# A change to a kernel

A Trainium2 kernel in raw Bass. Each change is traced through the code before it is run; then its result is given, and at the end why.

## The inputs

From the reference program:

~~~python
D_MODEL = 1024
BATCH = 1
SEQ = 512
DEPTH = 2
DEC_BATCH = 8
DEC_SEQ = 4
PAST_LEN = 4096
PAGE_SIZE = 128
N_MIXERS = 2
N_LRU = (DEPTH + 1) // 2
N_GDN = DEPTH // 2
CONV_W = 4
LRU_WIDTH = D_MODEL
LRU_BLOCKS = 4
LRU_BW = LRU_WIDTH // LRU_BLOCKS
LRU_C = 8.0
GDN_HEADS = 8
GDN_DK = 128
GDN_DV = 128
GDN_QK = GDN_HEADS * GDN_DK
GDN_VW = GDN_HEADS * GDN_DV
GDN_CONV_DIM = 2 * GDN_QK + GDN_VW
GDN_IN_DIM = GDN_CONV_DIM + GDN_VW + 2 * GDN_HEADS
GDN_CHUNK = 64
MEM_LEN = 256
XA_HEADS = 4
XA_HD = D_MODEL // XA_HEADS
D_FF = 3 * D_MODEL
N_EXPERTS = 8
TOP_K = 2
D_FF_EXPERT = D_FF // 2
DN_ALPHA = (2 * DEPTH) ** 0.25
DN_BETA = (8 * DEPTH) ** -0.25
LN_EPS = 1e-5
RMS_EPS = 1e-6
kernel_name = "hybrid_rglru_gdn_memxattn_decode_step"
~~~

The reference program's inputs, by name, type and shape:

~~~text
x_prompt: float32 [1, 512, 1024]
x_sample: float32 [8, 4, 1024]
mem_prompt: float32 [1, 256, 1024]
state_lru_h: float32 [1, 8, 1024]
state_lru_conv: float32 [1, 8, 3, 1024]
state_gdn_s: float32 [1, 8, 8, 128, 128]
state_gdn_conv: float32 [1, 8, 3, 3072]
cache_mem_k: float32 [2, 8, 256, 4, 256]
cache_mem_v: float32 [2, 8, 256, 4, 256]
ln_g: float32 [2, 3, 1024]
ln_b: float32 [2, 3, 1024]
xa_wq: float32 [2, 1024, 1024]
xa_wk: float32 [2, 1024, 1024]
xa_wv: float32 [2, 1024, 1024]
xa_wo: float32 [2, 1024, 1024]
lru_w_in: float32 [1, 1024, 2048]
lru_conv_w: float32 [1, 4, 1024]
lru_conv_b: float32 [1, 1024]
lru_gate_w: float32 [1, 4, 256, 512]
lru_gate_b: float32 [1, 4, 512]
lru_lambda: float32 [1, 1024]
lru_w_out: float32 [1, 1024, 1024]
gdn_w_in: float32 [1, 1024, 4112]
gdn_conv_w: float32 [1, 4, 3072]
gdn_a_log: float32 [1, 8]
gdn_dt_bias: float32 [1, 8]
gdn_norm_g: float32 [1, 128]
gdn_w_out: float32 [1, 1024, 1024]
ffn_w_gu: float32 [1, 1024, 6144]
ffn_w_down: float32 [1, 3072, 1024]
moe_router: float32 [1, 1024, 8]
moe_w_gu: float32 [1, 8, 1024, 3072]
moe_w_down: float32 [1, 8, 1536, 1024]
~~~

## The kernel

This version passes the check below. Parts that the changes do not touch are left out, as marked.

~~~python
import concourse.bass as bass
from concourse import mybir
from contextlib import ExitStack
P = 128
D, KT = 1024, 8
TP, NB, TS = 512, 8, 4
NS = NB * TS
T = TP + NS
HT = T // 2
CW, HIST = 4, 3
EXTP = HIST + TP
SEG = HIST + TS
# ... lines 13 to 16 left out
GH, C, NC = 8, 128, 4
NT = NC + 1
NE, FF, FT = 8, 1536, 12
HALVES = 2
# ... lines 21 to 28 stand in the diff
WIDE = 4
SPLITS = 4
TBANK = (5, 6, 7, 0, 1, 2, 3, 5, 6, 7)
EARLY = 3
BLK = 4
ALPHA = float((2 * NL) ** 0.25)
LRU_C = 8.0
RAW, SPLIT, PIECES = 4, 2, 4
RING, PAIRS = 3, NB
# ... lines 38 to 43 stand in the diff
    _in[_r % 2] += _n
    _out += _n
    IN_BY.append(_in[_r % 2])
    OUT_BY.append(_out)
_COLS = [("lcw", 8 * 4), ("lcb", 8), ("lgb", 16), ("lam", 8), ("h0", 64), ("lhist", 192),
         ("lng", 48), ("lnb", 48), ("gcw", 96), ("ng", 1), ("router", 64), ("wba", 128),
# ... lines 50 to 55 left out
_TABS = [("ident", 128), ("ones", 128), ("mincl", 128), ("levels", LEVELS * 128), ("smincl", 32), ("smask", NB)]
# ... lines 57 to 80 left out
    start, before = chain.base + chain.k, chain.total
# ... lines 82 to 95 left out
def trunk(nc, I, O):
    F, R = mybir.dt.float32, mybir.dt.float32r
    ALU, ACT, AX = mybir.AluOpType, mybir.ActivationFunctionType, mybir.AxisListType
    MUL, ADD, SUB = ALU.mult, ALU.add, ALU.subtract
    ds = bass.ds
    with ExitStack() as ctx:
# ... lines 102 to 108 left out
        flat = lambda v: v.rearrange("p a b -> p (a b)")
# ... lines 110 to 122 left out
        lnsq = sb("lnsq", [P, 2, T])
        lnr = sb("lnr", [P, T])
        ps = ctx.enter_context(nc.psum_tensor("ps", [P, 8, 512], F))
# ... lines 126 to 130 left out
        rows_y = nc.dram_tensor("rows_y", (ROWS, D), F, kind="Internal").ap()
# ... lines 132 to 146 left out
        def pc(name, a=0, b=None):
            lo, hi = PO[name]
            return par[:, lo + a:(hi if b is None else lo + b)]
# ... lines 150 to 152 left out
        ident, ones = tc("ident"), tc("ones")
# ... lines 154 to 163 left out
        ld_x, ld_par, ld_tab = sem("ld_x"), sem("ld_par"), sem("ld_tab")
# ... lines 165 to 187 left out
        r_pe, r_act, r_dve = sem("r_pe"), sem("r_act"), sem("r_dve")
# ... lines 189 to 195 left out
        m_sent, m_in, m_x, m_xe = sem("m_sent"), [sem("m_in0"), sem("m_in1")], sem("m_x"), sem("m_xe")
# ... lines 197 to 199 left out
        m_sum, SUM = lru_dve, 6 * BLK
# ... lines 201 to 204 left out
        m_silu, m_h, m_yt, m_tr, m_ye, m_out = (sem("m_silu"), sem("m_h"), sem("m_yt"), sem("m_tr"),
                                                sem("m_ye"), sem("m_out"))
        c_in_y, c_stat, c_rstd, c_norm, c_tr, c_ev = ([sem(f"c_in_y{t}") for t in range(NT)], sem("c_stat"),
                                                      sem("c_rstd"), sem("c_norm"), sem("c_tr"), sem("c_ev"))
# ... lines 209 to 277 left out
        A_p, A_pt = tk(4, MEM), tk(MT, TP)
        A_own = tk(KT, NB * NS)
        A_diag = A_own.rearrange("p g (b c) -> p g b c", b=NB)
        A_st = flat(A_pt).rearrange("p (a b) -> p a b", b=MEM)
# ... lines 282 to 284 left out
        own = bass.AP(A_own.tensor, A_own.offset, [A_own.ap[0], [NB * NS, KT], [NS + TS, NB], [1, TS]])
        crossed = ps[:, 3, 0:2 * P].rearrange("p (a h t) -> p h a t", a=2, h=XH)
        high, low = (v[:, :, TP:T].rearrange("p (h a) t -> p h a t", a=2) for v in (xh, xl))
# ... lines 288 to 290 left out
        R_i = tk(NT, 8).bitcast(mybir.dt.uint32)
        R_f, R_w, R_g, R_o, R_row = tk(NT, 8), tk(NT, 2), tk(NT, NE), tk(NT, NE), tk(T)
        R_over = tk(1).bitcast(mybir.dt.int32)
        R_sel, R_cum, R_sl, R_tmp = tk(NT + 1, 8), tk(NT + 1, 8), tk(NT, 8), tk(NT, 8)
# ... lines 295 to 298 left out
        R_at = tk(2, NT)
        R_slot = tk(2, NT).bitcast(mybir.dt.uint32)
        M_tri = tk(P)
        C_st, C_mv, C_rs, C_nb = tk(NT, 12), tk(NT, 2), tk(NT, 1), tk(NT, 1)
        M_half, M_sum, M_hf = tk(2, CMAX), tk(2, CMAX), tk(2, CMAX)
        tk(-(M_hf.offset - work[:, :].offset) % 8)
        M_x1 = tk(2 * KT * CMAX)
        M_hs = tk(2 * FT * CMAX)
# ... lines 307 to 312 stand in the diff
                return (moe_x0, moe_x1)[r % 2][:, 0:2 * KT * c].rearrange("p (k a c) -> p k a c", a=2, c=c)
            return (flat(x), M_x1)[r % 2][:, 0:KT * c].rearrange("p (k c) -> p k c", c=c)
        def hidden_of(r):
            c = CAPS[r]
            if r < WIDE:
# ... lines 318 to 320 left out
        T_x, M_in, M_y = tk(NT, D), [tk(2, D), tk(2, D)], tk(2, D)
        M_s, M_yt = tk(2, CMAX), tk(2, CMAX)
        tk = carve(moe_x, 2 * KT * T)
        Y_in = [(tk(D), tk(D)) for _ in range(NC)] + [(M_in[0][:, 0, :], M_in[0][:, 1, :])]
# ... lines 325 to 337 left out
        tk = carve(flat(x), KT * T)
# ... lines 339 to 345 left out
        G_spread = flat(G_t)
        spread = [G_spread[:, i * NB * NS:(i + 1) * NB * NS].rearrange("p (b c) -> p b c", b=NB) for i in range(2)]
        own_s = [bass.AP(v.tensor, v.offset, [v.ap[0], [NS + TS, NB], [1, TS]]) for v in spread]
        G_strips = [v[:, 0:2, :] for v in G_dt]
        G_sq, G_qg = lnsq[:, 0, :], lnsq[:, 1, :]
        G_ors = lnr
# ... lines 352 to 355 left out
        def _(sp):
            def load(t, offset, shift, lo=0, hi=RAW):
                for j in range(lo, hi):
# ... lines 359 to 362 left out
                    sp.dma_start(raw[:, j:j + 1, :, :], I["weights"][ds(t * RAW + (j + shift), 1)].rearrange(
# ... lines 364 to 370 left out
            def cache(l):
                for i in range(RING, PAIRS):
                    sp.wait_ge(c_used, PAIRS * l + i - RING + 1)
                    sp.dma_start(A_ring[i % RING], I["cache"][l, 2 * i:2 * i + 2].rearrange("i p c -> p i c")).then_inc(
# ... lines 375 to 377 left out
            sp.dma_start(x[:, :, :], I["xT"]).then_inc(ld_x, 16)
# ... lines 379 to 398 left out
            sp.wait_ge(r_dve, ORDER)
            held = [sp.value_load(R_ki[0:1, r:r + 1], min_val=0, max_val=NE - 1) for r in range(NE)]
            def expert_slot(n):
                r, q = divmod(n, 36)
                j = (S_MOE + n) % RAW
                sp.dma_start(raw[:, j:j + 1, :, :], I["weights"][ds(held[r] * 36 + (W_MOE + q), 1)].rearrange(
# ... lines 405 to 408 left out
            sp.wait_ge(r_dve, COUNTED)
# ... lines 410 to 414 left out
            with sp.Else():
                for n in range(RAW, NE * 36):
                    if n - RAW < WIDE * 36:
# ... lines 418 to 424 left out
        def _(pool):
            nc.gpsimd.memset(flat(lnsq)[:, 0:D], 0.0).then_inc(zeroed, 1)
            pool.wait_ge(ld_tab, 16)
            one_col = tc("ones", 0, 1).to_broadcast((P, KT * P // PIECES))
            def split(t, first, offset):
                for j in range(RAW):
# ... lines 431 to 433 left out
                    for q in range(PIECES):
                        k0, k1 = q * KT // PIECES, (q + 1) * KT // PIECES
                        nc.gpsimd.tensor_tensor(flat(h1[:, k0:k1]), flat(r1[:, k0:k1]), one_col, MUL).then_inc(pool_hi, 1)
                    for q in range(PIECES):
                        k0, k1 = q * KT // PIECES, (q + 1) * KT // PIECES
                        pool.wait_ge(pool_hi, PIECES * t * RAW + (PIECES * (j - offset) + q + 1))
                        low = nc.gpsimd.tensor_tensor(flat(l1[:, k0:k1]), flat(r1[:, k0:k1]), flat(h1[:, k0:k1]).bitcast(F), SUB)
# ... lines 441 to 454 left out
            pool.wait_ge(r_dve, COUNTED)
# ... lines 456 to 458 left out
            with pool.Else():
                pool.wait_ge(zero_st, 16 * ZEROS)
                pool.wait_ge(r_dve, SLOTTED)
                for tt in range(NT):
                    n = P if tt < NC else NS
                    pool.wait_ge(t_h, NT + tt + 1)
                    for m in range(2):
                        nc.gpsimd.indirect_dma_start(
                            out=rows_x, out_offset=bass.IndirectOffsetOnAxis(ap=R_slot[0:n, m, tt:tt + 1], axis=0),
                            in_=T_x[0:n, tt, :], in_offset=None).then_inc(m_sent, 16)
                pool.wait_ge(m_sent, 16 * 2 * NT)
                def fetch(r):
                    c, b = CAPS[r], BASE[r]
                    if r >= 2:
                        pool.wait_ge(m_x, r - 1)
# ... lines 474 to 476 left out
                def hidden_parts(r, f):
                    c, n = CAPS[r], r * FT + f
# ... lines 479 to 482 left out
                    nc.gpsimd.tensor_tensor(own[:, f, 1, :], M_hf[:, f % 2, 0:c], own[:, f, 0, :].bitcast(F), SUB).then_inc(m_hp, 1)
                for r in range(3):
                    fetch(r)
                for f in range(FT - 1):
                    hidden_parts(0, f)
                for r in range(NE):
                    c, b = CAPS[r], BASE[r]
# ... lines 490 to 495 stand in the diff
                        pool.dma_start(rows_y[b + P:b + c, :], M_y[2 * P - c:P, 1, :]).then_inc(m_out, 16)
                    if r + 3 < NE:
                        fetch(r + 3)
# ... lines 499 to 511 stand in the diff
            mm = nc.tensor.matmul
            def lin_steps(slot, direct, par_, i, ah, al, fresh=None, per=6, signals=(ln_xh, ln_xl)):
                pe.wait_ge(w_split, slot + (1 - direct))
                c = 0
# ... lines 516 to 566 left out
            def layer_norm(n):
# ... lines 568 to 575 left out
                for h in range(2):
                    last = mm(ps[:, 6 + h, 0:HT], ones, lnsq[:, 0, h * HT:(h + 1) * HT], start=True, stop=True)
                last.then_inc(ln_sum, 1)
                pe.wait_ge(z_sq, n + 1)
                for h in range(2):
                    last = mm(ps[:, 4 + h, 0:HT], ones, lnsq[:, 1, h * HT:(h + 1) * HT], start=True, stop=True)
# ... lines 582 to 585 left out
            def last_norm(n):
                pe.wait_ge(z_sum, n + 1)
                for h in range(2):
                    last = mm(ps[:, 4 + h, 0:HT], ones, lnsq[:, 0, h * HT:(h + 1) * HT], start=True, stop=True)
                last.then_inc(ln_sum, 1)
                for k in range(KT):
                    pe.wait_ge(ln_sq, k + 1)
                    for h in range(2):
                        last = mm(ps[:, 6 + h, 0:HT], ones, lnsq[:, k % 2, h * HT:(h + 1) * HT],
# ... lines 595 to 880 left out
            def head(h):
# ... lines 882 to 890 left out
                nc.tensor.transpose(ps[0:NS, 7, 320:320 + NS], G_sbl[0:NS, :], ident[0:NS, 0:NS]).then_inc(d_pt, 1)
# ... lines 892 to 966 left out
            for v in range(1, LEVELS):
                last = nc.tensor.transpose(ps[:, 5 + v // 4, (v % 4) * P:(v % 4 + 1) * P], tc("levels", v * P, (v + 1) * P), ident)
# ... lines 969 to 985 left out
            def turn_tokens(lo, hi):
                for i in range(lo, hi):
                    hf, tt = divmod(i, NT)
# ... lines 989 to 991 left out
                    for k in range(4):
                        last = nc.tensor.transpose(ps[0:w, TBANK[i], k * P:(k + 1) * P], x[:, 4 * hf + k, tt * P:tt * P + w], ident)
                    last.then_inc(t_tr, 1)
            for k in range(KT):
                pe.wait_ge(ln_x, KT * 4 + k + 1)
                for tt in range(NT):
                    n = P if tt < NC else NS
                    last = mm(ps[0:n, tt, 0:NE], x[:, k, tt * P:tt * P + n], pc("router", 8 * k, 8 * k + 8),
                              start=(k == 0), stop=(k == KT - 1))
                if k == KT - 1:
                    last.then_inc(r_pe, 1)
# ... lines 1003 to 1005 left out
            pe.wait_ge(r_dve, LOADED)
            turn_tokens(EARLY, EARLY + 4)
            pe.wait_ge(r_act, TRIANGLE)
            pe.wait_ge(r_dve, CHOSEN)
            mm(ps[:, 4, 0:(NT + 1) * 8], M_tri, R_sel.rearrange("p a b -> p (a b)"), start=True, stop=False)
            mm(ps[:, 4, 0:(NT + 1) * 8], ones, R_cum.rearrange("p a b -> p (a b)"), start=False, stop=True).then_inc(r_pe, 1)
            turn_tokens(EARLY + 4, 2 * NT)
            def expert_rows(r):
                c = CAPS[r]
                pe.wait_ge(m_in[r % 2], IN_BY[r])
                if r:
                    pe.wait_ge(m_ye, KT * (r - 1))
                for k in range(KT):
                    o = (k % 2) * CMAX
                    last = nc.tensor.transpose(ps[:, 4 + k // 2, o:o + P], M_in[r % 2][:, 0, k * P:(k + 1) * P], ident)
                    if c > P:
                        last = nc.tensor.transpose(ps[:, 4 + k // 2, o + c - P:o + c], M_in[r % 2][:, 1, k * P:(k + 1) * P], ident)
                last.then_inc(m_x, 1)
            def turn(r, d):
                c = CAPS[r]
                pe.wait_ge(m_yt, KT * r + d + 1)
                if d >= 2:
                    pe.wait_ge(m_ye, KT * r + d - 1)
                elif d == 0 and r + 1 < NE:
                    if r + 1 < WIDE:
                        pe.wait_ge(m_xl, XL + KT // 2 * (r + 2))
                    else:
                        pe.wait_ge(m_xe, KT // 2 * (r + 2))
                last = nc.tensor.transpose(ps[:, 4 + d % 2, 0:P], M_yt[:, d % 2, 0:P], ident)
# ... lines 1035 to 1040 stand in the diff
                pe.wait_ge(m_xe, KT // 2 * (r + 1))
                for q in range(24):
                    slot, g, j = e36 + q, q // 4, q % 4
                    if j % 2 == 0:
                        ge(pe, m_h, (r - WIDE) * FT + g * 2 + (j // 2 - 1))
                    if r == WIDE and q in (0, 2):
# ... lines 1047 to 1049 left out
                        last = mm(ps[:, j // 2, (j % 2) * c:(j % 2 + 1) * c], raw[:, slot % RAW, k, :], own[:, k, :],
                                  start=(k == 0), stop=(k == KT - 1))
                    last.then_inc(w_used, 1)
                    if q == 1 and r == WIDE:
# ... lines 1054 to 1059 stand in the diff
                for q in range(KT * FT):
                    d, f = divmod(q, FT)
                    slot, k = e36 + 24 + q // KT, q % KT
                    if k == 0:
# ... lines 1064 to 1077 left out
            def wide_expert(r):
                own, hid, base = rows_of(r), hidden_of(r), r * 36
                pe.wait_ge(m_xl, XL + KT // 2 * (r + 1))
                for q in range(24):
                    f, j = q // 2, q % 2
                    if j == 0:
                        if r or f >= 2:
                            pe.wait_ge(m_sum, SUM + r * FT + f - 1)
# ... lines 1086 to 1095 left out
                for q in range(KT * FT):
# ... lines 1097 to 1100 left out
                    if q == 0:
                        pe.wait_ge(m_sum, SUM + r * FT + FT - 1)
                    elif f == 0 and d == 2:
                        pe.wait_ge(m_sum, SUM + r * FT + FT)
# ... lines 1105 to 1113 left out
            pe.wait_ge(r_dve, COUNTED)
            over = pe.value_load(R_over[0:1, 0:1], min_val=0, max_val=1)
            with pe.If(over > 0):
                pe.wait_ge(r_dve, GATES)
                for tt in range(NC):
                    nc.tensor.transpose(ps[0:NE, 5, tt * P:(tt + 1) * P], R_gp[:, tt, :], ident)
                nc.tensor.transpose(ps[0:NE, 6, 0:NS], R_gp[0:NS, NC, :], ident[0:NS, 0:NS]).then_inc(r_pe, 1)
                pe.wait_ge(r_row, 2)
                experts(NE, S_MOE, 32, HALVES, 5)
                pe.wait_ge(f_y, KT * (HALVES + NE))
                last_norm(5)
            with pe.Else():
                expert_rows(0)
# ... lines 1127 to 1134 stand in the diff
                        if tt >= 2:
                            pe.wait_ge(c_ev, 2 * (tt - 2) + hf + 1)
                        for k in range(4):
                            last = nc.tensor.transpose(ps[:, b, k * P:k * P + n], T_x[0:n, tt, (4 * hf + k) * P:(4 * hf + k + 1) * P],
                                                       ident[0:n, 0:n])
                        last.then_inc(c_tr, 1)
            pe.end_ifs()
        @nc_block.scalar
        def _(act):
            A = nc.scalar.activation
            s = Serial(act, act_chain)
            act.dma_start(A_mem, I["memT"].rearrange("p (a b) -> p a b", b=MEM)).then_inc(mem_in, 16)
            act.wait_ge(mem_in, 16)
            act.dma_start(tab[:, :], I["tables"]).then_inc(ld_tab, 16)
            act.dma_start(par[:, :], I["params"]).then_inc(ld_par, 16)
            lgw = I["lru_gate"]
# ... lines 1151 to 1164 left out
            act.wait_ge(ld_x, 16)
# ... lines 1166 to 1172 left out
            for i in range(ZEROS):
                n = min(P, ROWS - i * P)
                act.dma_start(rows_x[i * P:i * P + n, :], flat(lnsq)[0:n, 0:D]).then_inc(zero_st, 16)
            act.wait_ge(ld_par, 16)
            act.wait_ge(ld_tab, 16)
            def squares(n):
                act.preload_act_table_set("natural_log_exp_and_others")
                for t in range(KT):
# ... lines 1181 to 1186 left out
                    s(A(lnr[:, :] if t else lnsq[:, 1, :], x[:, t, :], ACT.Square), z_pw, KT * n + t + 1)
            def upper(n, k):
                act.wait_ge(ln_n, n * KT + k + 1)
                s(A(xh[:, k, :], x[:, k, :], ACT.Identity, bias=pc("lnb", n * 8 + k, n * 8 + k + 1),
                    scale=pc("lng", n * 8 + k, n * 8 + k + 1)), ln_xh, n * KT + k + 1)
            def result(n, k):
                act.wait_ge(ln_n, n * KT + k + 1)
                s(A(x[:, k, :], x[:, k, :], ACT.Identity, bias=pc("lnb", n * 8 + k, n * 8 + k + 1),
                    scale=pc("lng", n * 8 + k, n * 8 + k + 1)), ln_x, n * KT + k + 1)
            def layer_norm(n):
                lo, hi = KV1_AT[n] if n in KV1_AT else (0, 0)
                act.wait_ge(ln_sum, n + 1)
                s(A(two(lnsq[:, 0, :]), pair(3), ACT.Square, scale=D ** -0.5), z_mean, n + 1)
# ... lines 1200 to 1202 left out
                s(A(lnr[:, :], lnr[:, :], ACT.Ln, bias=pc("eps5"), scale=1.0 / D))
                s(A(lnr[:, :], lnr[:, :], ACT.Exp, scale=-0.5), ln_std, n + 1)
# ... lines 1205 to 1214 left out
            def last_norm(n):
                act.preload_act_table_set("natural_log_exp_and_others")
                for k in range(KT):
# ... lines 1218 to 1220 left out
                    s(A(lnsq[:, k % 2, :], x[:, k, :], ACT.Square), ln_sq, k + 1)
                act.wait_ge(ln_var, n + KT)
                s(A(two(lnr[:, :]), pair(3), ACT.Ln, bias=pc("eps5"), scale=1.0 / D))
                s(A(lnr[:, :], lnr[:, :], ACT.Exp, scale=-0.5), ln_std, n + 1)
# ... lines 1225 to 1232 left out
            def piece(l, i):
                act.dma_start(A_ring[i], I["cache"][l, 2 * i:2 * i + 2].rearrange("i p c -> p i c")).then_inc(c_in[i], 16)
# ... lines 1235 to 1295 left out
            def sigmoid(b):
                ge(act, lru_dve, 6 * (b - 1) + 6)
                for g in range(4):
                    act.wait_ge(lru_gate_full, 4 * b + g + 1)
                    dst = (L_r, L_i)[g // 2]
# ... lines 1301 to 1384 left out
            def rows(h):
                ge(act, d_at, h)
                for r, dst in enumerate((G_gc, G_be)):
                    act.dma_start(dst, I["scratch"][r, h:h + 1, :].to_broadcast((P, T))).then_inc(d_row, 16)
            def history(h):
                ge(act, d_conv, 3 * (h - 1) + 1)
                act.dma_start(G_hist, I["gdn_hist"][h].rearrange("p (a b) -> p a b", a=3)).then_inc(d_hist, 16)
# ... lines 1392 to 1411 left out
            def state_in(h):
                ge(act, d_sout, 32 * h)
                act.dma_start(G_s0, I["gdn_s0"][h].rearrange("p (a b) -> p a b", a=NB)).then_inc(d_s0, 16)
# ... lines 1415 to 1435 left out
            for r in range(2):
                act.dma_start(I["scratch"][r], B_r[r][0:GH, :]).then_inc(row_st, 16)
# ... lines 1438 to 1523 left out
            act.dma_start(A_mem, I["memT"].rearrange("p (a b) -> p a b", b=MEM)).then_inc(mem_in, 16)
# ... lines 1525 to 1528 left out
            for i in range(RING):
                piece(1, i)
            attention(1)
            act.wait_ge(out_done, 128)
# ... lines 1533 to 1538 stand in the diff
                act.wait_ge(t_tr, i + 1)
                s(A(T_x[0:w, tt, 512 * hf:512 * hf + 512], ps[0:w, TBANK[i], :], ACT.Copy), t_h, i + 1)
            act.wait_ge(r_dve, DIFFERENCE)
            s(A(R_w[:, :, 0:1], R_w[:, :, 0:1], ACT.Exp), r_act, EXPONENT)
            def expert_rows(r):
                c = CAPS[r]
                act.wait_ge(m_x, r + 1)
                own = rows_of(r)
                for i in range(KT // 2):
                    s(A(own[:, 2 * i:2 * i + 2, 0, :] if r < WIDE else own[:, 2 * i:2 * i + 2, :],
                        ps[:, 4 + i, 0:2 * CMAX].rearrange("p (a b) -> p a b", b=CMAX)[:, :, 0:c], ACT.Copy),
                      m_xe, KT // 2 * r + i + 1)
            def evict(r, d):
# ... lines 1552 to 1556 left out
                s(A(M_yt[:, d % 2, 0:CAPS[r]], ps[:, 2 + d % 2, 0:CAPS[r]], ACT.Copy), m_yt, r * KT + d + 1)
            def expert(r):
                c, e12, e36 = CAPS[r], r * FT, S_MOE + r * 36
                for f in range(FT):
                    act.wait_ge(w_used, e36 + 2 * f + 2)
                    ge(act, m_h, e12 - WIDE * FT + f - 1)
# ... lines 1563 to 1567 left out
            def high_weights(n):
                if n < WIDE * 36:
# ... lines 1570 to 1573 left out
            def wide_expert(r):
                c, e12, base = CAPS[r], r * FT, r * 36
                own = hidden_of(r)
                for f in range(FT):
# ... lines 1578 to 1584 left out
                    act.wait_ge(m_sum, SUM + e12 + f + 1)
# ... lines 1586 to 1600 left out
                        s(A(M_half[:, d % 2, 0:c], ps[:, d % 4, c:2 * c], ACT.Copy), m_half, HALF + r * PER + FT + d + 1)
                        d += 1
                    high_weights(base + n + SPLITS)
            act.wait_ge(r_dve, COUNTED)
# ... lines 1605 to 1617 stand in the diff
                    s(A(xh[:, k, :], x[:, k, :], ACT.Copy), ln_xh, KT * (NLN - 2) + k + 1)
                act.wait_ge(r_row, 2)
                act.dma_start(I["scratch"][0], R_row[0:NE, :]).then_inc(row_st, 16)
                act.wait_ge(row_st, 48)
                def gate_row(e, first):
                    if not first:
                        act.wait_ge(f_h, (e + HALVES) * FT)
                    act.dma_start(F_g, I["scratch"][0, ds(e, 1), :].to_broadcast((P, T))).then_inc(g_in, 16)
# ... lines 1626 to 1638 left out
            with act.Else():
# ... lines 1640 to 1643 left out
                for r in range(NE):
                    (wide_expert if r < WIDE else expert)(r)
                act.preload_act_table_set("natural_log_exp_and_others")
                for tt in range(NT):
                    n = P if tt < NC else NS
                    act.wait_ge(c_stat, tt + 1)
                    s(A(C_rs[0:n, tt, :], C_mv[0:n, tt, 1:2], ACT.Ln, bias=pc("eps5")[0:n, :]))
# ... lines 1651 to 1656 left out
        def _(dve):
            V = nc.vector
            s = Serial(dve, dve_chain)
            def split_low(dst, src, hi, sm, val):
                s(V.tensor_tensor(dst, src, hi.bitcast(F), SUB), sm, val)
# ... lines 1662 to 1666 left out
            def layer_norm(n):
                def centre(k):
                    s(V.scalar_tensor_tensor(two(x[:, k, :]), pair(3), -1.0 / D, two(x[:, k, :]), MUL, ADD))
# ... lines 1670 to 1672 left out
                s(V.tensor_tensor(two(lnr[:, :]), pair(2), two(lnsq[:, 0, :]), SUB))
                s(V.tensor_scalar(lnr[:, :], lnr[:, :], 0.0, None, ALU.max), z_var, n + 1)
                centre(1)
                dve.wait_ge(ln_std, n + 1)
                for k in range(KT):
                    if k >= 2:
                        centre(k)
                    s(V.tensor_tensor(x[:, k, :], x[:, k, :], lnr[:, :], MUL), ln_n, n * KT + k + 1)
# ... lines 1681 to 1684 left out
            def last_norm(n):
# ... lines 1686 to 1688 left out
                for k in range(KT):
                    s(V.scalar_tensor_tensor(two(x[:, k, :]), pair(2), -1.0 / D, two(x[:, k, :]), MUL, ADD), ln_d, k + 1)
                dve.wait_ge(ln_std, n + 1)
                for k in range(KT):
                    s(V.tensor_tensor(x[:, k, :], x[:, k, :], lnr[:, :], MUL), ln_n, n * KT + k + 1)
            def add_tile(t, n):
                if t:
                    s(V.tensor_tensor(lnsq[:, 0, :], x[:, 0, :] if t == 1 else lnsq[:, 0, :], x[:, t, :], ADD),
                      *((z_sum, n + 1) if t == KT - 1 else ()))
            def add_square(t, n):
                if t:
                    dve.wait_ge(z_pw, KT * n + t + 1)
                    add = V.tensor_tensor(lnsq[:, 1, :], lnsq[:, 1, :], lnr[:, :], ADD)
                    s(add, *((z_acc, (KT - 2) * n + t) if t < KT - 1 else (z_sq, n + 1)))
            def residual(slot, n):
                done = (0, 1, 1, 2, 3)[n]
                for t in range(8):
                    if n == 3:
                        s(V.tensor_tensor(x[:, t, :], xh[:, t, :].bitcast(F), xl[:, t, :].bitcast(F), ADD))
# ... lines 1708 to 1972 left out
            def head(h):
# ... lines 1974 to 2023 left out
                for c in range(NC):
                    dve.wait_ge(d_o, h * NC + (c + 1))
                    if c:
                        s(V.scalar_tensor_tensor(G_s[:, c % 2, :], G_s[:, (c + 1) % 2, :], G_eg[:, p, c * P + P - 1:c * P + P],
                                                 ps[:, 4, c * P:(c + 1) * P], MUL, ADD), d_s, h * NC + (c + 1))
# ... lines 2029 to 2051 left out
            for r in range(NE):
                s(V.memset(R_limit[:, r:r + 1], 8.0 * CAPS[r]))
                s(V.memset(R_base[:, r:r + 1], BASE[r] - 1.0))
# ... lines 2055 to 2060 left out
            dve.wait_ge(r_pe, LOGITS)
            s(V.tensor_copy(R_l[:, 0:NC, :], ps[:, 0:NC, 0:NE]))
            s(V.tensor_copy(R_l[0:NS, NC, :], ps[0:NS, NC, 0:NE]), r_dve, LOADED)
            for tt in range(NT):
                s(V.max(R_m[:, tt, :], R_l[:, tt, :]))
                s(V.max_index(R_i[:, tt, :], R_m[:, tt, :], R_l[:, tt, :]))
            s(V.tensor_tensor(R_w[:, :, 0:1], R_m[:, :, 1:2], R_m[:, :, 0:1], SUB), r_dve, DIFFERENCE)
            s(V.tensor_copy(R_f, R_i))
            iob = pc("iota").unsqueeze(1).to_broadcast((P, NT, 8))
            for m, dst in ((0, R_g), (1, R_o)):
                s(V.tensor_tensor(dst, iob, R_f[:, :, m:m + 1].to_broadcast((P, NT, 8)), ALU.is_equal))
            s(V.tensor_tensor(R_sel[:, 0:NC, :], R_g[:, 0:NC, :], R_o[:, 0:NC, :], ADD))
            s(V.tensor_tensor(R_sel[0:NS, NC, :], R_g[0:NS, NC, :], R_o[0:NS, NC, :], ADD))
            s(V.tensor_copy(R_cum[:, 1, :], R_sel[:, 0, :]))
            for u in range(1, NT):
                s(V.tensor_tensor(R_cum[:, u + 1, :], R_cum[:, u, :], R_sel[:, u, :], ADD), *((r_dve, CHOSEN) if u == NT - 1 else ()))
            dve.wait_ge(r_pe, RANKS)
            s(V.scalar_tensor_tensor(R_key, ps[:, 4, NT * 8:(NT + 1) * 8], 8.0, pc("iota"), MUL, SUB))
            s(V.max(R_km, R_key))
            s(V.max_index(R_ki, R_km, R_key), r_dve, ORDER)
            s(V.tensor_tensor(R_ov, R_km, R_limit, ALU.is_gt))
            s(V.tensor_reduce(R_over, R_ov, AX.X, ALU.max), r_dve, COUNTED)
            s(V.tensor_copy(R_kf, R_ki))
            s(V.tensor_tensor(R_perm, R_kf.unsqueeze(1).to_broadcast((P, NE, 8)),
                              pc("iota").unsqueeze(2).to_broadcast((P, NE, 8)), ALU.is_equal))
            s(V.tensor_tensor(R_pb, R_perm, R_base.unsqueeze(1).to_broadcast((P, NE, 8)), MUL))
            s(V.tensor_reduce(R_start, R_pb, AX.X, ADD))
            s(V.tensor_tensor(R_sl[:, 0:NC, :], ps[:, 4, 0:NC * 8].rearrange("p (a b) -> p a b", b=8),
                              R_start.unsqueeze(1).to_broadcast((P, NC, 8)), ADD))
            s(V.tensor_tensor(R_sl[0:NS, NC, :], ps[0:NS, 4, NC * 8:NT * 8], R_start[0:NS, :], ADD))
            for m, src in ((0, R_g), (1, R_o)):
                s(V.tensor_tensor(R_tmp, R_sl, src, MUL))
                s(V.tensor_reduce(R_at[:, m, :], R_tmp, AX.X, ADD))
            s(V.tensor_copy(R_slot, R_at), r_dve, SLOTTED)
            dve.wait_ge(r_act, EXPONENT)
# ... lines 2096 to 2101 stand in the diff
                if d == 0 and r:
                    dve.wait_ge(m_out, OUT_BY[r - 1])
                s(V.tensor_copy(M_y[:, 0:n, d * P:(d + 1) * P], ps[:, 4 + d % 2, 0:n * P].rearrange("p (a b) -> p a b", b=P)),
                  m_ye, r * KT + d + 1)
            def expert(r):
                c, e12, own = CAPS[r], r * FT, hidden_of(r)
                for f in range(FT):
                    dve.wait_ge(m_silu, e12 + f + 1)
                    s(V.tensor_tensor(own[:, f, :], M_s[:, f % 2, 0:c], ps[:, f % 2, c:2 * c], MUL), m_h, e12 - WIDE * FT + f + 1)
                    if f == 0 and r == WIDE:
# ... lines 2112 to 2117 stand in the diff
                if n < WIDE * 36:
                    slot = S_MOE + n
                    dve.wait_ge(m_wh, WH + n + 1)
                    s(V.tensor_tensor(moe_wl[:, n % SPLITS], raw[:, slot % RAW], moe_wh[:, n % SPLITS].bitcast(F), SUB), m_wl, WL + n + 1)
            def low_rows(r):
                if r < WIDE:
                    c, own = CAPS[r], rows_of(r)
                    for i in range(KT // 2):
                        dve.wait_ge(m_xe, KT // 2 * r + i + 1)
                        s(V.tensor_tensor(own[:, 2 * i:2 * i + 2, 1, :],
                                          ps[:, 4 + i, 0:2 * CMAX].rearrange("p (a b) -> p a b", b=CMAX)[:, :, 0:c],
                                          own[:, 2 * i:2 * i + 2, 0, :].bitcast(F), SUB), m_xl, XL + KT // 2 * r + i + 1)
            def wide_expert(r):
                c, e12, base = CAPS[r], r * FT, r * 36
                own = hidden_of(r)
                for f in range(FT):
# ... lines 2134 to 2137 left out
                    s(V.tensor_tensor(M_sum[:, :, 0:c], ps[:, 2 * (f % 2):2 * (f % 2) + 2, 0:c], M_half[:, :, 0:c], ADD), m_sum, SUM + e12 + f + 1)
# ... lines 2139 to 2150 left out
                s(V.tensor_tensor(own[:, f, 1, :], M_hf[:, f % 2, 0:c], own[:, f, 0, :].bitcast(F), SUB), m_hp, HP0 + 2 * (e12 + f + 1))
# ... lines 2152 to 2156 left out
                for n in range(24, 36):
                    if d < KT and n + 1 == 24 + ((d + 1) * FT + KT - 1) // KT:
# ... lines 2159 to 2163 left out
                        s(V.tensor_tensor(M_yt[:, d % 2, 0:c], ps[:, d % 4, 0:c], M_half[:, d % 2, 0:c], ADD), m_yt, r * KT + d + 1)
# ... lines 2165 to 2169 left out
            with dve.If(over > 0):
# ... lines 2171 to 2173 left out
                for m, dst in ((0, R_g), (1, R_o)):
                    s(V.tensor_tensor(dst, dst, R_w[:, :, 1 - m:2 - m].to_broadcast((P, NT, NE)), MUL))
                s(V.tensor_tensor(R_g, R_g, R_o, ADD))
                for tt in range(NT):
                    s(V.tensor_tensor(R_mix[:, tt, :].rearrange("p (r e) -> p r e", e=NE),
                                      R_perm.rearrange("p e r -> p r e"),
                                      R_g[:, tt, :].unsqueeze(1).to_broadcast((P, NE, NE)), MUL))
                s(V.tensor_reduce(R_gp, R_mix.rearrange("p t (r e) -> p t r e", e=NE), AX.X, ADD), r_dve, GATES)
                dve.wait_ge(r_pe, TURNED)
                s(V.tensor_copy(R_row[0:NE, 0:TP], ps[0:NE, 5, :]), r_row, 1)
                s(V.tensor_copy(R_row[0:NE, TP:T], ps[0:NE, 6, 0:NS]), r_row, 2)
                experts(NE, S_MOE, HALVES, True, 5)
# ... lines 2186 to 2193 stand in the diff
                    if r == WIDE:
                        dve.wait_ge(m_sent, 16 * 2 * NT)
                        for tt in range(NT):
                            n = P if tt < NC else NS
                            s(V.tensor_scalar(T_x[0:n, tt, :], T_x[0:n, tt, :], ALPHA, None, MUL))
# ... lines 2199 to 2208 stand in the diff
                def normalise(tt):
                    n = P if tt < NC else NS
# ... lines 2211 to 2216 stand in the diff
                        statistics(tt + 1)
# ... lines 2218 to 2223 stand in the diff
    import numpy as np
    import concourse.bacc as bacc
    from concourse.bass_utils import run_bass_kernel_spmd as run
    g = {k: np.asarray(v) for k, v in inputs.items()}
# ... lines 2228 to 2264 left out
    put("lng", g["ln_g"].reshape(NLN, KT, P).transpose(2, 0, 1))
    put("lnb", g["ln_b"].reshape(NLN, KT, P).transpose(2, 0, 1))
# ... lines 2267 to 2277 left out
    tab[:, TO["ident"][0]:TO["ident"][1]] = i == j
# ... lines 2279 to 2290 left out
    ins = {
        "xT": feat(np.concatenate([g["x_prompt"].reshape(TP, D), g["x_sample"].reshape(NS, D)], 0)),
        "weights": weights, "params": par, "tables": tab, "lru_gate": gw,
        "places": np.broadcast_to(np.arange(CAP, dtype=np.float32), (P, CAP)),
# ... lines 2295 to 2305 left out
    I = {k: nc.dram_tensor(k, v.shape, f32, kind="ExternalInput").ap() for k, v in ins.items()}
    O = {k: nc.dram_tensor("out_" + k, v, f32, kind="ExternalOutput").ap() for k, v in outs.items()}
    I["scratch"] = nc.dram_tensor("scratch", (2, GH, T), f32, kind="Internal").ap()
    trunk(nc, I, O)
# ... lines 2310 to 2322 left out
~~~

## The check

Each version is built for the chip and then run in the instruction-level simulator with its race detector on. The run must end, and the outputs must be finite and agree with the reference within bounds. A version can fail by a data race, a semaphore race, a deadlock, NaN or inf, wrong values, a read of memory that it has not written, or a refusal by the build. The simulator fills memory that was never written with NaN and refuses most reads of bytes that still belong to an earlier tile.

## Change 1, to the kernel above

~~~diff
--- before.py
+++ after.py
@@ -21,8 +21,8 @@
 KV1_AT = {0: (0, 4), 1: (4, 8), 2: (8, 12), 3: (12, 16)}
 LEVELS = 7
 SLEVELS = 2
-CAP = 192
 CAPS = (208, 192, 168, 160, 144, 136, 128, 128)
+CAP = max(CAPS)
 CMAX = max(CAPS)
 BASE = tuple(sum(CAPS[:r]) for r in range(8))
 ROWS = sum(CAPS)
@@ -38,6 +38,7 @@
 SLOTS = 16 + 8 + 4 * 8 + HALVES * 36 + GH * 4 + 8 + 4 * 8 + NE * 36
 NEG = -1.0e30
 ZEROS = -(-ROWS // P)
+SHARED, SHARED_T = 6, 2
 IN_BY, OUT_BY, _in, _out = [], [], [0, 0], 0
 for _r in range(NE):
     _n = 16 * (2 if CAPS[_r] > P else 1)
@@ -307,6 +308,12 @@
         moe_x0 = nc.alloc_sbuf_tensor_at("moe_x0", [P, 2 * KT * CMAX], R, offset=base_x)
         moe_x1 = nc.alloc_sbuf_tensor_at("moe_x1", [P, 2 * KT * CMAX], R, offset=base_work + 4 * (M_x1.offset - work[:, :].offset))
         moe_hs = nc.alloc_sbuf_tensor_at("moe_hs", [P, 2 * FT * CMAX], R, offset=base_work + 4 * (M_hs.offset - work[:, :].offset))
+        IOTA = flat(lnsq)[:, 6 * P:6 * P + CAP]
+        Z_share = flat(lnsq)[:, 0:NT * P].rearrange("p (t c) -> p t c", c=P)
+        Z_tmp = flat(lnsq)[:, NT * P:NT * P + P]
+        Z_turned = lnr
+        Z_at, Z_w, Z_wl = R_g.rearrange("p a b -> p (a b)")[:, 0:2 * NT].rearrange("p (m t) -> p m t", m=2), R_f.rearrange("p a b -> p (a b)")[:, 0:2 * NT].rearrange("p (m t) -> p m t", m=2), R_o.rearrange("p a b -> p (a b)")[:, 0:2 * NT].rearrange("p (m t) -> p m t", m=2)
+        Z_slot = R_i.rearrange("p a b -> p (a b)")[:, 0:2 * NT].rearrange("p (m t) -> p m t", m=2)
         def rows_of(r):
             c = CAPS[r]
             if r < WIDE:
@@ -490,6 +497,8 @@
                     if r + 1 < WIDE:
                         for f in range(2):
                             hidden_parts(r + 1, f)
+                    if r == NE - 1:
+                        continue
                     pool.wait_ge(m_ye, KT * (r + 1))
                     pool.dma_start(rows_y[b:b + P, :], M_y[:, 0, :]).then_inc(m_out, 16)
                     if c > P:
@@ -499,13 +508,14 @@
                     if r + 1 < WIDE:
                         for f in range(2, FT - 1):
                             hidden_parts(r + 1, f)
-                pool.wait_ge(m_out, OUT_BY[NE - 1])
+                pool.wait_ge(m_x, NE)
+                pool.wait_ge(m_out, OUT_BY[NE - 2])
                 for tt in range(NT):
                     n = P if tt < NC else NS
                     for m in range(2):
                         nc.gpsimd.indirect_dma_start(
-                            out=Y_in[tt][m][0:n, :], out_offset=None, in_=rows_y,
-                            in_offset=bass.IndirectOffsetOnAxis(ap=R_slot[0:n, m, tt:tt + 1], axis=0)).then_inc(c_in_y[tt], 16)
+                            out=Y_in[tt][m][0:n, :], out_offset=None, in_=rows_y[0:BASE[NE - 1], :],
+                            in_offset=bass.IndirectOffsetOnAxis(ap=Z_slot[0:n, m, tt:tt + 1], axis=0)).then_inc(c_in_y[tt], 16)
             pool.end_ifs()
         @nc_block.tensor
         def _(pe):
@@ -1035,6 +1045,21 @@
                 if c > P:
                     last = nc.tensor.transpose(ps[:, 4 + d % 2, P:2 * P], M_yt[:, d % 2, c - P:c], ident)
                 last.then_inc(m_tr, 1)
+            def turn_shares():
+                pe.wait_ge(r_dve, SHARED + 1)
+                pe.wait_ge(m_xe, KT // 2 * NE)
+                for tt in range(NT):
+                    n = P if tt < NC else NS
+                    last = nc.tensor.transpose(ps[:, 6 + tt // NC, (tt % NC) * P:(tt % NC) * P + n], Z_share[0:n, tt, :], ident[0:n, 0:n])
+                last.then_inc(r_pe, 1)
+            def last_products(tt):
+                n = P if tt < NC else NS
+                for hf in range(2):
+                    if tt >= 2:
+                        pe.wait_ge(c_stat, tt - 1)
+                    last = mm(ps[0:n, 4 + 2 * (tt % 2) + hf, :], Z_turned[:, tt * P:tt * P + n], M_y[:, 0, 512 * hf:512 * hf + 512],
+                              start=True, stop=True)
+                last.then_inc(r_pe, 1)
             def expert(r):
                 c, e12, e36 = CAPS[r], r * FT, S_MOE + r * 36
                 own, hid = rows_of(r), hidden_of(r)
@@ -1054,6 +1079,8 @@
                         turn(r - 1, KT - 2)
                     if q == 3 and r:
                         turn(r - 1, KT - 1)
+                    if q == 5 and r == NE - 1:
+                        turn_shares()
                 if r + 1 < NE:
                     expert_rows(r + 1)
                 pe.wait_ge(m_h, (r - WIDE + 1) * FT)
@@ -1127,8 +1154,14 @@
                 for r in range(NE):
                     (wide_expert if r < WIDE else expert)(r)
                 turn(NE - 1, KT - 1)
+                pe.wait_ge(r_dve, SHARED + 2)
+                pe.wait_ge(m_ye, KT * NE)
+                last_products(0)
+                last_products(1)
                 for tt in range(NT):
                     n = P if tt < NC else NS
+                    if tt + 2 < NT:
+                        last_products(tt + 2)
                     pe.wait_ge(c_norm, tt + 1)
                     for hf in range(2):
                         b = 2 * (tt % 2) + hf
@@ -1533,6 +1566,7 @@
             s(A(M_tri, tc("mincl"), ACT.Exp), r_act, TRIANGLE)
             squares(4)
             layer_norm(4)
+            act.dma_start(IOTA, I["places"]).then_inc(ld_x, 16)
             for i in range(2 * NT):
                 hf, tt = divmod(i, NT)
                 w = P if tt < NC else NS
@@ -1605,13 +1639,15 @@
             over = act.value_load(R_over[0:1, 0:1], min_val=0, max_val=1)
             def columns(tt):
                 n = P if tt < NC else NS
-                for hf in range(2):
+                for hf in range(2 if tt < NC - 1 else 1):
                     act.wait_ge(c_tr, 2 * tt + hf + 1)
                     for i in range(4):
                         k = 4 * hf + i
                         s(A(x[:, k, tt * P:tt * P + n], ps[:, 2 * (tt % 2) + hf, i * P:i * P + n], ACT.Identity,
                             bias=pc("lnb", 40 + k, 41 + k), scale=pc("lng", 40 + k, 41 + k)),
                           *((c_ev, 2 * tt + hf + 1) if i == 3 else ()))
+                if tt >= NC - 1:
+                    act.wait_ge(m_sum, SUM + WIDE * FT + tt - NC + 2)
                 act.dma_start(O["y"][:, :, tt * P:tt * P + n], x[:, :, tt * P:tt * P + n]).then_inc(out_done, 16)
             with act.If(over > 0):
                 for k in range(KT):
@@ -2096,6 +2132,27 @@
             s(V.tensor_scalar(R_w[:, :, 1:2], R_w[:, :, 0:1], 1.0, None, ADD))
             s(V.reciprocal(R_w[:, :, 1:2], R_w[:, :, 1:2]))
             s(V.tensor_tensor(R_w[:, :, 0:1], R_w[:, :, 0:1], R_w[:, :, 1:2], MUL))
+            def combine(tt):
+                n = P if tt < NC else NS
+                z = T_x[0:n, tt, :]
+                dve.wait_ge(c_in_y[tt], 32)
+                for m in range(2):
+                    s(V.scalar_tensor_tensor(z, Y_in[tt][m][0:n, :], Z_w[0:n, m, tt:tt + 1], z, MUL, ADD))
+            def shares():
+                rw = R_w.rearrange("p t m -> p m t")
+                for m in range(2):
+                    s(V.tensor_scalar(Z_at[:, m, :], R_at[:, m, :], float(BASE[NE - 1]), None, SUB))
+                    s(V.tensor_scalar(Z_wl[:, m, :], Z_at[:, m, :], 0.0, None, ALU.is_ge))
+                    s(V.tensor_tensor(Z_wl[:, m, :], Z_wl[:, m, :], rw[:, 1 - m, :], MUL))
+                    s(V.tensor_tensor(Z_w[:, m, :], rw[:, 1 - m, :], Z_wl[:, m, :], SUB))
+                    s(V.tensor_scalar(R_tmp.rearrange("p a b -> p (a b)")[:, m * NT:(m + 1) * NT], R_at[:, m, :], BASE[NE - 1] - 1.0, None, ALU.min))
+                s(V.tensor_copy(Z_slot, R_tmp.rearrange("p a b -> p (a b)")[:, 0:2 * NT].rearrange("p (m t) -> p m t", m=2)))
+                for tt in range(NT):
+                    n = P if tt < NC else NS
+                    for m, dst in ((0, Z_share[0:n, tt, :]), (1, Z_tmp[0:n, :])):
+                        s(V.tensor_scalar(dst, IOTA[0:n, 0:P], Z_at[0:n, m, tt:tt + 1], Z_wl[0:n, m, tt:tt + 1], ALU.is_equal, MUL))
+                    s(V.tensor_tensor(Z_share[0:n, tt, :], Z_share[0:n, tt, :], Z_tmp[0:n, :], ADD),
+                      *((r_dve, SHARED + 1) if tt == NT - 1 else ()))
             def turned(r, d):
                 n = 2 if CAPS[r] > P else 1
                 dve.wait_ge(m_tr, r * KT + d + 1)
@@ -2112,6 +2169,12 @@
                         turned(r - 1, KT - 2)
                     if f == 1 and r:
                         turned(r - 1, KT - 1)
+                    if r == NE - 1 and f == 4:
+                        dve.wait_ge(r_pe, SHARED_T + 1)
+                        s(V.tensor_copy(Z_turned[:, 0:TP], ps[:, 6, :]))
+                        s(V.tensor_copy(Z_turned[:, TP:T], ps[:, 7, 0:NS]), r_dve, SHARED + 2)
+                    if r == NE - 1 and f >= FT - NT:
+                        combine(f - (FT - NT))
                 for d in range(KT - 1):
                     turned(r, d)
             def low_weights(n):
@@ -2186,8 +2249,10 @@
                 last_norm(5)
             with dve.Else():
                 s = Serial(dve, dve_chain2)
+                dve.wait_ge(ld_x, 32)
                 for n in range(SPLITS):
                     low_weights(n)
+                shares()
                 low_rows(0)
                 for r in range(NE):
                     (wide_expert if r < WIDE else expert)(r)
@@ -2199,10 +2264,9 @@
                 turned(NE - 1, KT - 1)
                 def statistics(tt):
                     n = P if tt < NC else NS
-                    z = T_x[0:n, tt, :]
-                    dve.wait_ge(c_in_y[tt], 32)
-                    for m in range(2):
-                        s(V.scalar_tensor_tensor(z, Y_in[tt][m][0:n, :], R_w[0:n, tt, 1 - m:2 - m], z, MUL, ADD))
+                    dve.wait_ge(r_pe, SHARED_T + tt + 2)
+                    z = T_x[0:n, tt, :].rearrange("p (a b) -> p a b", b=512)
+                    s(V.tensor_tensor(z, z, ps[0:n, 4 + 2 * (tt % 2):6 + 2 * (tt % 2), :], ADD))
                     for i in range(2):
                         s(V.bn_stats(C_st[0:n, tt, 6 * i:6 * i + 6], T_x[0:n, tt, 512 * i:512 * i + 512]))
                     s(V.bn_aggr(C_mv[0:n, tt, :], C_st[0:n, tt, :]), c_stat, tt + 1)
@@ -2211,6 +2275,14 @@
                     dve.wait_ge(c_rstd, tt + 1)
                     s(V.tensor_scalar(T_x[0:n, tt, :], T_x[0:n, tt, :], C_mv[0:n, tt, 0:1], C_rs[0:n, tt, :], SUB, MUL),
                       c_norm, tt + 1)
+                def half_columns(tt):
+                    n = P if tt < NC else NS
+                    dve.wait_ge(c_tr, 2 * tt + 2)
+                    for i in range(4):
+                        k = 4 + i
+                        s(V.tensor_scalar(x[:, k, tt * P:tt * P + n], ps[:, 2 * (tt % 2) + 1, i * P:i * P + n],
+                                          pc("lng", 40 + k, 41 + k), pc("lnb", 40 + k, 41 + k), MUL, ADD),
+                          *((m_sum, SUM + WIDE * FT + tt - NC + 2) if i == 3 else ()))
                 statistics(0)
                 for tt in range(NT):
                     if tt + 1 < NC:
@@ -2218,6 +2290,8 @@
                     normalise(tt)
                     if tt + 1 == NC:
                         statistics(NC)
+                half_columns(NC - 1)
+                half_columns(NC)
             dve.end_ifs()
 N_OUT = 2 + 2 * NL + 2 + NT
 def kernel(**inputs):
~~~

### Trace

1. Hunks in order.
   - `CAP = max(CAPS)` moves from 192 to 208.
   - `SHARED, SHARED_T = 6, 2` are offsets on `r_dve` and `r_pe`.
   - New views: `IOTA`, `Z_share` and `Z_tmp` on `lnsq`; `Z_turned` on `lnr`; `Z_at`, `Z_w`, `Z_wl`, `Z_slot` on `R_g`, `R_f`, `R_o`, `R_i`.
   - Pool skips the last expert's store and gathers early from `rows_y[0:BASE[7]]` through `Z_slot`.
   - PE gains `turn_shares` (banks 6, 7) and `last_products` (banks 4 to 7).
   - ACT loads `IOTA` on `ld_x`. `columns` does one half for tt = 3 and 4, then waits on `m_sum`.
   - DVE gains `combine`, `shares`, the `Z_turned` copy and `half_columns`; `statistics` now adds from PSUM.

2. Views. `lnsq` flattens to 2*544 = 1088. `Z_share` takes 0:640, `Z_tmp` 640:768, `IOTA` 768:976. They are disjoint and in range. The places array is built from `CAP`, so its 208 columns match.

3. Does the `IOTA` load hit a reader from norm 4? Those bytes are lnsq[:, 1, 224:432], read by the PE sums. `result` waits `ln_n`, which DVE raises after its `pair(2)` arithmetic on those sums. ACT issues the DMA after `layer_norm(4)`, so the reads are over. `ld_x` reaches 32 only with both loads, and DVE waits 32 before `shares()`. Closed.

4. Arithmetic of `shares`. BASE[7] = 208+192+168+160+144+136+128 = 1136. `Z_at` = slot - 1136. `Z_wl` keeps the weight where `Z_at` >= 0, and `Z_w` is the remainder. The gather slot is min(slot, 1135), so a last-expert token gathers a written row with weight 0. `IOTA == Z_at` over 0..127 gives the share matrix. The weight index 1 - m matches the removed `R_w[0:n, tt, 1 - m:2 - m]`. In this branch `R_f` and `R_i` have had their last printed read, and the old contents of `R_g` and `R_o` are read further only in the overflow branch. All of this is DVE work under the chain. Correct.

5. Counters. `r_pe` has two printed increments before the branch, so `turn_shares` makes 3 and `last_products(tt)` makes 4 + tt. `statistics` waits `SHARED_T + tt + 2` = 4 + tt. `r_dve` runs through LOADED, DIFFERENCE, CHOSEN, ORDER, COUNTED and SLOTTED, which is six; then 7 and 8. They agree.

6. Expert 7, order of waits. PE at q = 5 needs `r_dve` 7, raised before expert 0, and all `m_xe`, already awaited by this expert. DVE at f = 4 waits `r_pe` 3. PE's q = 4 needs only `m_h` 37, the first f, so no cycle. Pool's `OUT_BY[6]` needs `m_ye` 56, made by `turned(6, 7)` at f = 1. DVE first waits `c_in_y` at f = 7, later than f = 1. No cycle there.

7. Does the early gather overwrite live bytes? `m_x` >= 8 means PE has transposed expert 7's rows, after every earlier PE matmul; the Trainium skill's TensorE page states that matmuls complete in program order. `M_in[0]` last served expert 6, so it is free. `Y_in[0..3]` lies in `moe_x`; the lines saying what else lies there are left out. Expert 7's rows are in `M_x1`, as 7 is odd. The source slice ends at 1136 and the stores of all seven experts into it are awaited. Nothing printed conflicts.

8. Banks at the tail. `last_products(0)` writes 4 and 5 after `m_ye` 64; `last_products(1)` writes 6 and 7 after `r_dve` 8, when DVE has copied the shares out. `last_products(2)` waits `c_stat` 1, `(3)` waits 2, `(4)` waits 3, each being the earlier reader of its pair. The transposes use banks 0 to 3. For tt = 4, PE waits `c_ev` 5 and 6, both made by `columns(2)`. Closed.

9. `half_columns`. `m_sum` ends the wide experts at SUM + 48. tt = 3 makes SUM + 49, tt = 4 makes SUM + 50, matching ACT's waits. DVE issues them after `normalise(4)`, which needs `c_rstd` 5. Whether ACT runs `columns(3)` before that signal is in lines left out, so nothing is concluded from it.

10. The value given with `c_ev` in `columns`. The loop is now `range(2 if tt < NC - 1 else 1)`, but the value is still `2 * tt + hf + 1`. By hand: tt = 0 makes 1 and 2, tt = 1 makes 3 and 4, tt = 2 makes 5 and 6. tt = 3 has hf = 0 only, with value 7, and the seventh increment is real. tt = 4 has hf = 0 only, with value 2*4 + 0 + 1 = 9, but the increment is the eighth. Nothing else printed raises `c_ev`: `half_columns` signals `m_sum`.

11. Does the value matter, given that no other engine waits for 9? The body of `Serial` is left out, so its role must come from its uses. In the kernel before the change, `columns` ends with `s(A(x[...] ...), c_ev, 2 * tt + hf + 1)` and the next line is `act.dma_start(O["y"]..., x[...])`, with no printed wait between them. A DMA issued from ACT's sequencer is not held by an activation still in flight; the Trainium skill's PSUM page says that the sequencer waits for dispatch, not completion. The earlier store passed the race detector, so the call itself must hold the queue until the activation signals. With the semaphore given as an argument, the wait that does so is on that semaphore at that value. Elsewhere the values are kept as exact counts, such as `m_h, e12 - WIDE * FT + f + 1`, which suits that reading.

12. Following that reading: at tt = 4 ACT waits `c_ev` >= 9 with `c_ev` at 8 for ever. The last `O["y"]` store is never issued, and the run cannot end. If `Serial` instead delays its wait to the next `s` call, this is ACT's last printed one and the wait might never be emitted; the unguarded store before the change speaks against that.

13. Weighing. Routing arithmetic, PSUM reuse and the early gather close on printed lines. The one mismatch is the `c_ev` value 9 against eight increments, and it is met on every schedule that reaches tt = 4. The forecast is a hang at the tail of the ACT queue. The remaining doubt is the unseen body of `Serial`.

Verdict before the run: it deadlocks (chance of passing: 27 in 100).

### Result

The version deadlocked.

~~~text
DeadlockException: Deadlock detected!
simulate(): machine quiescent with 5 timeline(s) still parked — deadlock:
  The program has branches, so an instruction said to be still to come may never run.
  Core 0: ACT is stuck at I-25610 (EventSemaphore, just before kernel.py:1651): c_ev (Sem198) is 8 and must be >= 9. Everything found on this core that adds to it has run; ACT I-25608 (Activation, kernel.py:1646) is the last in program order.
  Core 0: PL is stuck at I-30673 (EventSemaphore, just after kernel.py:516): barrier_Pool_Activation_PE_DVE_SP_gather (Sem96) is 2 and must be >= 4. ACT I-30664 (Drain, just after kernel.py:1651) would add 1, but comes 3 instructions after I-25610, where ACT is stuck; 1 more instruction would add to it.
  Core 0: SP is stuck at I-30659 (UnconditionalBranch, just after kernel.py:411): out_done (Sem115) is 192 and must be >= 208. ACT I-25611 (DMACopy, kernel.py:1651) would add 16, but comes 1 instruction after I-25610, where ACT is stuck.
  Core 0: DVE is stuck at I-30669 (EventSemaphore, just after kernel.py:2283): barrier_Pool_Activation_PE_DVE_SP_release (Sem97) is 0 and must be >= 1. PL I-30674 (EventSemaphore) would add 4, but comes 1 instruction after I-30673, where PL is stuck.
  Core 0: PE is stuck at I-30667 (EventSemaphore, just after kernel.py:1171): barrier_Pool_Activation_PE_DVE_SP_release (Sem97) is 0 and must be >= 1. PL I-30674 (EventSemaphore) would add 4, but comes 1 instruction after I-30673, where PL is stuck.
~~~

## Trying a fix

Steps 10 to 12 found this fault. The ACT line gives `c_ev` at 8 and a wait for 9 before kernel.py:1651. The PL, SP, DVE and PE lines follow from it: `out_done` 192 lacks the last 16, and the barriers lack ACT. The repair tried here supplies 8, the real count.

~~~diff
--- before.py
+++ after.py
@@ -1646,5 +1646,5 @@
                         s(A(x[:, k, tt * P:tt * P + n], ps[:, 2 * (tt % 2) + hf, i * P:i * P + n], ACT.Identity,
                             bias=pc("lnb", 40 + k, 41 + k), scale=pc("lng", 40 + k, 41 + k)),
-                          *((c_ev, 2 * tt + hf + 1) if i == 3 else ()))
+                          *((c_ev, min(2 * tt + hf + 1, 2 * NC)) if i == 3 else ()))
                 if tt >= NC - 1:
                     act.wait_ge(m_sum, SUM + WIDE * FT + tt - NC + 2)
~~~

The values become 1 to 6, then 7 and 8, one for each of the eight increments, and PE's waits for at most 6 are untouched. ACT can then issue the last store, which takes `out_done` from 192 to 208, and reach the barrier. The `m_sum` values SUM + 49 and SUM + 50 also match their increments. What remains is that the stopped run never compared outputs, so a wrong share or gathered row could still show. Chance of passing: 85 in 100.

The patched version passed the check.

The run confirms that the value 8 frees ACT and that the outputs agree; the patched version was not run on a chip. The patch cures the fault: ACT still waits for its last activation before the store, now at a count that is reached. It changes one number, adds no order, and gives up no part of the change. The overflow branch may not have run, so it is not proven.

## Why change 1 failed

A wait on a semaphore must name a count that its increments reach; this comes from the code and the message. Before the change each of the five token tiles ran both halves, so `2 * tt + hf + 1` counted exactly, from 1 to 10. The shortened loop broke that for the last tile only. A chip would hang too (not run), since the wait is an instruction of ACT's own stream and no increment is left.

The trace in hindsight. The forecast was right. Steps 10 and 11 decided it, and both hold. Step 11 rested on the left-out body of `Serial`, inferred from the unguarded store in the earlier kernel; the message bears it out with an EventSemaphore on `c_ev` ahead of the DMACopy. The doubt in step 12, that the wait "might never be emitted", is settled: it is emitted.

Step 9 left open whether ACT runs `columns(3)` before it signals `c_rstd` 5. All eight `c_ev` increments ran and only tile 4's store was missing, so tile 3 got through. Step 7 left the neighbours of `Y_in` in `moe_x` open; the patched version, differing in this one expression, passed and shows no fault there.

To carry over. When a loop that signals a semaphore loses iterations, recount the increments against every value passed with that semaphore, including the value a chaining helper makes its own engine wait for before a store.
